# A change to a kernel

A Trainium2 kernel in raw Bass. Each change is traced through the code before it is run; then its result is given, and at the end why.

## The inputs

From the reference program:

~~~python
D_MODEL = 1024
BATCH = 1
SEQ = 256
DEPTH = 2
GRID_W = 64
CTX_LEN = 256
NORM_EPS = 1e-6
ROPE_BASE = 10000.0
DEEPNORM_ALPHA = (2.0 * DEPTH) ** 0.25
DEEPNORM_BETA = (8.0 * DEPTH) ** -0.25
MLA_HEADS = 8
MLA_Q_LORA = 256
MLA_KV_LORA = 128
MLA_NOPE = 64
MLA_ROPE = 32
MLA_V = 64
MLA_SCALE = (MLA_NOPE + MLA_ROPE) ** -0.5
DN_HEADS = 8
DN_HEAD_DIM = 64
DN_WIDTH = DN_HEADS * DN_HEAD_DIM
DN_CONV = 5
DN_CHUNK = 64
GQA_HEADS = 8
GQA_KV_HEADS = 2
GQA_GROUP = GQA_HEADS // GQA_KV_HEADS
GQA_HEAD_DIM = 64
GQA_SCALE = GQA_HEAD_DIM ** -0.5
WINDOW = 128
Q_BLOCK = 128
N_EXPERTS = 64
TOP_K = 8
N_GROUPS = 8
TOPK_GROUPS = 4
EXPERT_DIM = 256
SHARED_DIM = 256
ROUTED_SCALE = 2.5
EXPERT_BLOCK = 128
IN_SIZES = (MLA_Q_LORA, MLA_KV_LORA, MLA_ROPE,
            3 * DN_WIDTH, 2 * DN_HEADS, 2 * DN_HEADS, DN_WIDTH,
            GQA_HEADS * GQA_HEAD_DIM, GQA_KV_HEADS * GQA_HEAD_DIM, GQA_KV_HEADS * GQA_HEAD_DIM,
            3 * D_MODEL)
D_IN = sum(IN_SIZES)
~~~

The reference program's inputs, by name, type and shape:

~~~text
x: float32 [1, 256, 1024]
c: float32 [1, 1024]
ctx: float32 [1, 256, 1024]
c_ctx: float32 [1024]
w_ada: float32 [2, 1024, 6144]
b_ada: float32 [2, 6144]
w_in: float32 [2, 1024, 6336]
mla_q_norm: float32 [2, 256]
mla_kv_norm: float32 [2, 128]
w_uq: float32 [2, 256, 768]
w_ukv: float32 [2, 128, 1024]
dn_conv: float32 [2, 5, 1536]
dn_a_log: float32 [2, 2, 8]
dn_dt_bias: float32 [2, 2, 8]
dn_norm: float32 [2, 64]
gqa_sink: float32 [2, 8]
w_o_mla: float32 [2, 512, 1024]
w_o_dn: float32 [2, 512, 1024]
w_o_gqa: float32 [2, 512, 1024]
w_out: float32 [2, 1024, 1024]
ln1_g: float32 [2, 1024]
ln1_b: float32 [2, 1024]
w_router: float32 [2, 1024, 64]
router_bias: float32 [2, 64]
w_exp_gate: float32 [2, 64, 1024, 256]
w_exp_up: float32 [2, 64, 1024, 256]
w_exp_down: float32 [2, 64, 256, 1024]
w_sh_gate: float32 [2, 1024, 256]
w_sh_up: float32 [2, 1024, 256]
w_sh_down: float32 [2, 256, 1024]
ln2_g: float32 [2, 1024]
ln2_b: float32 [2, 1024]
~~~

## The kernel

This version passes the check below. Parts that the changes do not touch are left out, as marked.

~~~python
from contextlib import ExitStack
import numpy as np
import concourse.bass as bass
from concourse import mybir
F32 = mybir.dt.float32
I32 = mybir.dt.int32
ALU = mybir.AluOpType
ACT = mybir.ActivationFunctionType
AX = mybir.AxisListType
P = 128
D = 1024
KT = D // P
DEPTH = 2
SEG = 256
T = 2 * SEG
NT = T // P
EPS = 1e-6
# ... lines 18 to 20 left out
H = 8
NOPE, ROPE, HD = 64, 32, 64
# ... lines 23 to 29 left out
DW = H * HD
NE, TOPK, NG, TOPG = 64, 8, 8, 4
# ... lines 32 to 49 left out
ZW = 1728
# ... lines 51 to 115 left out
class Chain:
    def __init__(self, eng, sem):
        self.eng, self.sem, self.n = eng, sem, 0
    def add(self, ins):
        ins.then_inc(self.sem, 1)
        self.n += 1
    def sync(self):
        self.eng.wait_ge(self.sem, self.n)
    def run(self, ins):
        self.add(ins)
        self.sync()
def trunk(nc, a, out, depth=DEPTH):
    with ExitStack() as ctx:
# ... lines 129 to 132 left out
        def sem(name):
            if name not in taken:
                taken[name] = shared[len(taken)]
            return taken[name]
        def own_sem(name):
            return ctx.enter_context(nc.semaphore(name))
        X = sb("X", [P, NT, D])
        UT = sb("UT", [P, KT, T])
        CB = sb("CB", [P, NCONST])
        BIG = sb("BIG", [P, 27904 + 3 * 4096])
        AR = BIG[:, 0:27904]
        RING = BIG[:, 27904:27904 + 3 * 4096].rearrange("p (s n) -> p s n", s=3)
        SM = sb("SM", [P, 1040])
        MT = sb("MT", [P, 2, 2, KT])
# ... lines 147 to 152 left out
        PS = ctx.enter_context(nc.psum_tensor("PS", [P, 8, 512], F32))
# ... lines 154 to 157 left out
        def cst(name):
            o, n = CAT[name]
            return CB[:, o:o + n]
        ident = cst("ident")
        def ar(off, *dims):
            n = int(np.prod(dims))
            v = AR[:, off:off + n]
            if len(dims) == 1:
                return v
            names = "abcde"[:len(dims)]
            return v.rearrange(f"p ({' '.join(names)}) -> p {' '.join(names)}", **{c: k for c, k in zip(names[1:], dims[1:])})
        def sm(off, *dims):
            n = int(np.prod(dims))
            v = SM[:, off:off + n]
            if len(dims) == 1:
                return v
            names = "abcde"[:len(dims)]
            return v.rearrange(f"p ({' '.join(names)}) -> p {' '.join(names)}", **{c: k for c, k in zip(names[1:], dims[1:])})
# ... lines 176 to 195 left out
        for l in range(depth):
            for c, (src, _, n) in enumerate(ZCH):
# ... lines 198 to 205 left out
            for b, nm in enumerate(("w_o_mla", "w_o_dn", "w_o_gqa")):
# ... lines 207 to 212 left out
            if l < depth - 1:
                use(("router", l), [(0, *by_k(a["w_router"][l], NE))])
                use(("shgu", l), [(0, *by_k(a["w_sh_gate"][l], FE)), (KT * FE, *by_k(a["w_sh_up"][l], FE))])
                use(("shd", l), [(0, *by_k(a["w_sh_down"][l], D))])
# ... lines 217 to 219 left out
        for n, moves in enumerate(plan):
# ... lines 221 to 223 left out
            base = RING[:, where[key] % 3, off:off + int(np.prod(dims))]
            return base.rearrange("p (k n) -> p k n", k=dims[0])
        def landed(pe, key):
            n = where[key]
            pe.wait_ge(s_slot[n % 3], ready[n])
        s_shared = [own_sem(f"s_shared{i}") for i in range(4)]
        ROUTER = AR[:, 0:KT * T].rearrange("p (k n) -> p k n", k=KT)[:, :, 0:NE]
# ... lines 231 to 239 stand in the diff
        moe_dma = [{k: [own_sem(f"s_moe{l}_{k}{q}") for q in range(2)] for k in ("xg", "sc")} for l in range(depth)]
        moe = {}
        later = {}
        CS = sm(704, KT, 32)
        def ada_product(e, chunk, b, off):
            w = slot(("ada", *chunk), 0, KT, 512)
# ... lines 246 to 262 left out
        def shift_and_scale(e, turned, s):
            for w in range(2):
                dst = MT[:, w].rearrange("p g (i q) -> p i q g", i=2)
                if w:
                    e.tensor_scalar(dst, turned[:, 2:4], 1.0, None, ALU.add).then_inc(s, 1)
                else:
                    e.tensor_copy(dst, turned[:, 0:2]).then_inc(s, 1)
# ... lines 270 to 272 left out
        def modulation(e, l, which, dst, s, segs):
            n = 0
            for i, w in enumerate(which):
                for g in segs:
                    e.dma_start(dst[:, g, i, :], mod_d[l, g:g + 1, w * D:(w + 1) * D].broadcast_to([P, D])).then_inc(s, 16)
# ... lines 278 to 281 left out
        def stage_start():
            s_c, s_ct, s_cs, s_b, s_ps, s_ev, s_rt, s_mt, s_tp, s_te, s_ted = (
                sem(f"s_u0_{x}") for x in ("c", "ct", "cs", "b", "ps", "ev", "rt", "mt", "tp", "te", "ted"))
            s_id, s_x = sem("s_u0_id"), [sem(f"s_u0_x{t}") for t in range(NT)]
            first_loads.update(ident=s_id, x=s_x)
            cr = SM[0:2 * KT, 64:64 + P]
            row = ar(16896, len(ADA_FIRST), P)
            def act(e, ch):
                e.dma_start(cr[0:KT], a["c_ctx"].rearrange("(k p) -> k p", p=P)).then_inc(s_c, 16)
                e.dma_start(cr[KT:2 * KT], a["c"][0].rearrange("(k p) -> k p", p=P)).then_inc(s_c, 16)
                e.wait_ge(s_ct, 1)
                e.activation(CS.rearrange("p k (r g) -> p k r g", g=2), PS[:, 7, 0:2 * KT].rearrange("p (o g k) -> p k o g", o=1, g=2).broadcast_to([P, KT, 16, 2]), ACT.Silu).then_inc(s_cs, 1)
                ada_bias(e, 0, 0, row, s_b)
                e.wait_ge(s_mt, 2)
                for t in range(NT):
                    e.wait_ge(s_tp, 2 * t + 1)
                    for k in range(4):
                        scale, shift = modulated(t, k)
                        m = e.activation(UT[:, k, t * P:(t + 1) * P], PS[:, 2 * t % 4, k * P:(k + 1) * P], ACT.Identity, bias=shift, scale=scale)
                    m.then_inc(s_te, 1)
            def pe(e):
                def turned(t):
                    e.wait_ge(s_x[t], 16)
                    for g in range(2):
                        n = 2 * t + g
                        if n >= 4:
                            e.wait_ge(s_ted if g else s_te, t - 1)
                        for k in range(4):
                            m = e.transpose(PS[:, n % 4, k * P:(k + 1) * P], X[:, t, (4 * g + k) * P:(4 * g + k + 1) * P], ident)
                        m.then_inc(s_tp, 1)
                e.wait_ge(s_id, 16)
                e.wait_ge(s_c, 32)
                e.transpose(PS[:, 7, 0:2 * KT], cr, ident[0:2 * KT, 0:2 * KT]).then_inc(s_ct, 1)
# ... lines 315 to 328 left out
                m.then_inc(s_rt, 1)
                turned(2)
                turned(3)
            def dve(e, ch):
                e.wait_ge(s_b, 64)
                for i in range(len(ADA_FIRST)):
                    e.wait_ge(s_ps, i + 1)
                    e.tensor_tensor(row[:, i], PS[:, 4 + i % 2, 0:P], row[:, i], ALU.add).then_inc(s_ev, 1)
                e.wait_ge(s_rt, 1)
                shift_and_scale(e, turned_rows(PS[:, 6, :]), s_mt)
                e.wait_ge(s_mt, 2)
                for t in range(NT):
                    e.wait_ge(s_tp, 2 * t + 2)
                    for k in range(4, 8):
                        scale, shift = modulated(t, k)
                        m = e.tensor_scalar(UT[:, k, t * P:(t + 1) * P], PS[:, (2 * t + 1) % 4, (k - 4) * P:(k - 3) * P], scale, shift, ALU.mult, ALU.add)
                    m.then_inc(s_ted, 1)
# ... lines 346 to 357 left out
        O_MLA, O_GQA, _ = OT
        DZ = ar(ZW * NT + 4096, NT, DW)
# ... lines 360 to 363 left out
        def stage_z(l, t0):
            s_ps, s_ea, s_ed = (sem(f"s_z_{x}") for x in ("ps", "ea", "ed"))
            s_g, s_ms, s_rt, s_cn, s_tp, s_te, s_pj, s_pe_, s_rq, s_hp, s_he = (
                sem(f"s_ml_{x}") for x in ("g", "ms", "rt", "cn", "tp", "te", "pj", "ev", "rq", "hp", "he"))
            if l == 0:
                s_ute, s_uted = sem("s_u0_te"), sem("s_u0_ted")
            gain = sm(0, 384)
            ss, rt = sm(384, 8), sm(392, 8)
# ... lines 372 to 396 left out
            def act(e, ch):
                e.dma_start(gain[:, 0:256], a["mla_q_norm"][l:l + 1, :].broadcast_to([P, 256])).then_inc(s_g, 16)
                e.dma_start(gain[:, 256:384], a["mla_kv_norm"][l:l + 1, :].broadcast_to([P, 128])).then_inc(s_g, 16)
                def heads_out(i):
                    kind, t = jobs[i]
                    for g in range(2):
                        e.wait_ge(s_hp, 2 * i + g + 1)
                        dst = qT if kind == "q" else kTm
                        e.activation(dst[0:QK, 4 * g:4 * g + 4, t * P:(t + 1) * P],
                                     PS[0:QK, 4 + g, :].rearrange("p (h q) -> p h q", h=4), ACT.Copy, scale=MLA_SCALE if kind == "q" else 1.0).then_inc(s_he, 1)
                def products_out(i):
# ... lines 408 to 411 left out
                    for g in range(2):
                        e.wait_ge(s_pj, 2 * i + g + 1)
                        b = PS[:, 2 + g, :]
                        if kind == "q":
                            e.activation(o[:, 4 * g:4 * g + 4, :], b[:, 0:384].rearrange("p (h n) -> p h n", h=4), ACT.Copy).then_inc(s_pe_, 1)
                        else:
                            kv = b.rearrange("p (h n) -> p h n", h=4)
                            e.activation(o[:, 4 * g:4 * g + 4, 0:NOPE], kv[:, :, 0:NOPE], ACT.Copy)
                            e.activation(V[:, t, 256 * g:256 * (g + 1)].rearrange("p (h n) -> p h n", h=4), kv[:, :, NOPE:], ACT.Copy).then_inc(s_pe_, 1)
                for what, i in order:
                    if what == "z" and i % 2 == 0:
                        c, t, dst, n = items[i]
                        e.wait_ge(s_ps, i + 1)
                        e.activation(ZA[:, t, dst:dst + n], PS[:, 6, 0:n], ACT.Copy).then_inc(s_ea, 1)
                    if what == "norm":
                        e.wait_ge(s_ms, 1)
                        e.activation(rt, ss, ACT.Sqrt).then_inc(s_rt, 1)
                    if what == "turn":
                        for t in range(NT):
                            e.wait_ge(s_tp, t + 1)
                            lo = 0 if t >= t0 else 2
                            e.activation(cT[:, lo:3, t * P:(t + 1) * P],
                                         PS[:, t % 2, lo * P:384].rearrange("p (k q) -> p k q", q=P), ACT.Copy).then_inc(s_te, 1)
# ... lines 435 to 439 left out
            def dve(e, ch):
                cq = [ZA[:, t, Z_CQ:Z_CQ + 256] for t in range(NT)]
                ckv = [ZA[:, t, Z_CKV:Z_CKV + 128] for t in range(NT)]
                def norms():
# ... lines 444 to 451 left out
                    e.wait_ge(s_rt, 1)
# ... lines 453 to 474 left out
                for what, i in order:
                    if what == "z" and i % 2:
                        c, t, dst, n = items[i]
                        e.wait_ge(s_ps, i + 1)
                        e.tensor_copy(ZA[:, t, dst:dst + n], PS[:, 7, 0:n]).then_inc(s_ed, 1)
# ... lines 480 to 483 left out
            def pe(e):
                def product(i):
                    c, t, dst, n = items[i]
# ... lines 487 to 561 left out
        def stage_gqa(l, t0):
            s_sk, s_tp, s_te = (sem(f"s_gq_{x}") for x in ("sk", "tp", "te"))
            groups = [("k", t) for t in range(NT)] + [("q", t) for t in range(t0, NT)]
            def act(e, ch):
                e.dma_start(sm(0, H), a["gqa_sink"][l:l + 1, :].broadcast_to([P, H])).then_inc(s_sk, 16)
                for i, (kind, t) in enumerate(groups):
                    e.wait_ge(s_tp, i + 1)
                    if kind == "k":
                        e.activation(kT2[:, :, t * P:(t + 1) * P], PS[:, i % 4, 0:256].rearrange("p (g q) -> p g q", g=2), ACT.Copy).then_inc(s_te, 1)
                    else:
                        e.activation(qT[:, 0:4, t * P:(t + 1) * P], PS[:, i % 4, :].rearrange("p (g q) -> p g q", g=4), ACT.Copy, scale=GQA_SCALE).then_inc(s_te, 1)
                e.wait_ge(s_sk, 16)
            def pe(e):
                for i, (kind, t) in enumerate(groups):
                    if i >= 4:
                        e.wait_ge(s_te, i - 3)
                    for j in range(2 if kind == "k" else 4):
                        part = KD[:, t, j].rearrange("p r n -> p (r n)") if kind == "k" else ZA[:, t, Z_GQ + j * P:Z_GQ + (j + 1) * P]
                        m = e.transpose(PS[:, i % 4, j * P:(j + 1) * P], part, ident)
                    m.then_inc(s_tp, 1)
            return dict(act=act, pe=pe)
        def stage_attend(l, gqa, t0):
            nm = f"s_at{int(gqa)}_"
            s_sc, s_mx, s_ex, s_es, s_p, s_t, s_pt, s_pv, s_o = (sem(nm + x) for x in ("sc", "mx", "ex", "es", "p", "t", "pt", "pv", "o"))
            steps = [(t, hp) for t in range(t0, NT) for hp in range(H // 2)]
            n = len(steps)
            dst = O_GQA if gqa else O_MLA
# ... lines 589 to 602 left out
            def pair(v, s):
                return v[:, 2 * s % 8:2 * s % 8 + 2]
            def pe(e):
# ... lines 606 to 626 left out
                def turned(s):
# ... lines 628 to 757 left out
        BACK = (1, 0, 3, 2)
        g2, gc, egc, ekg, beta, beg = (sm(64 * i, 2, NT, H) for i in range(6))
        gls = sm(384, NT, 2, 2, 4)
        def half(c):
            return slice(64 * c, 64 * c + 64)
# ... lines 763 to 773 left out
        def stage_dn_prep(l, t0):
            nm = f"s_dp_"
            s_w, s_zp, s_xc, s_cv, s_sl, s_tp, s_te, s_cw, s_ab, s_sq, s_ss, s_rt, s_sc, s_nrm, s_nrp, s_qp, s_qe, s_g, s_gp, s_ga, s_gb, s_gz, s_rv, s_bg, s_dz, s_m, s_cd, s_df, s_e = (
# ... lines 777 to 783 left out
            sq = ar(E0 + 2064, 2, D)
            rt, ss = sm(640, NT, 16), sm(912, NT, 16)
# ... lines 786 to 796 left out
            def act(e, ch):
# ... lines 798 to 837 left out
                for m in range(12 + 2):
# ... lines 839 to 856 left out
                    if m == 12:
                        for i, (t, which) in enumerate(turns):
                            e.wait_ge(s_qp, i + 1)
                            dst = (qTd, kTd)[which]
# ... lines 861 to 872 left out
            def dve(e, ch):
# ... lines 874 to 879 left out
                turned = PS[:, 7, 256:320].rearrange("p (t x h) -> p t x h", t=NT, x=2)
# ... lines 881 to 1034 left out
        O_DN = ar(B0 + 6144, 4, T)
        def o_tile(s, e):
            part = (0, 1, 2, 1)[s]
            return DT[:, e + (2 if s == 3 else 0), part * DW:(part + 1) * DW]
        def stage_dn_scan(l, t0):
# ... lines 1040 to 1094 left out
            def over_heads(v, k=H):
                return v.rearrange("p (o n) -> p o n", o=1).broadcast_to([P, k, v.shape[1]])
# ... lines 1097 to 1107 left out
            def pe(e):
                rev, blk = cst("rev"), cst("blk")
# ... lines 1110 to 1140 left out
                def turned(s):
# ... lines 1142 to 1253 left out
            def act(e, ch):
# ... lines 1255 to 1283 left out
                def v_new(s, k):
                    e.wait_ge(s_wt, 2 * s + k + 1)
                    e.activation(VN, steps(0), ACT.Copy).then_inc(s_vn, 1)
                e.sem_inc(s_e, 2)
                turned_keys(0)
                for s in range(n):
# ... lines 1290 to 1301 left out
                    e.activation(VK.rearrange("p t h n -> p t (h n)"), PS[:, RT:RT + 2, :], ACT.Copy).then_inc(s_vk, 1)
# ... lines 1303 to 1311 left out
            def dve(e, ch):
# ... lines 1313 to 1316 left out
                def gram_tiles(s):
# ... lines 1318 to 1327 left out
                    e.tensor_tensor(w, w, over_heads(first(cst("eye"), 0).rearrange("p a b -> p (a b)"), 2 * H), ALU.add).then_inc(s_n0, 1)
# ... lines 1329 to 1334 left out
                def level_xm(s, v, g):
                    e.wait_ge(s_x[g], 5 * s + v)
                    e.tensor_tensor(flat(XM[:, g]), of_set(XY[g], 0), over_heads(cst(f"lvl{v}")), ALU.mult).then_inc(s_xm[g], 1)
# ... lines 1338 to 1413 left out
            def pool(e, ch):
# ... lines 1415 to 1421 left out
                def first_factors(s):
# ... lines 1423 to 1426 left out
                    e.tensor_tensor(firsts(every(W0), 0), firsts(every(A[s % 2]), 0), over_heads(cst("nlvl0"), 2 * H), ALU.mult).then_inc(s_fm, 1)
                def query_factors(s):
                    if s in outs:
                        if s - 2 in outs:
                            e.wait_ge(s_o2, 4 * (s - 1 - outs[0]))
                        e.tensor_tensor(every(QKD[s % 2]), every(DD), over_heads(cst("tri"), 2 * H), ALU.mult).then_inc(s_dt, 1)
                def state_decay(s, k):
                    e.wait_ge(s_S, 1 + 2 * (2 * s + k))
                    e.tensor_tensor(S2, S, gls[:, s, k].rearrange("p d (j o) -> p d j o", o=1).broadcast_to([P, 2, 4, HD]), ALU.mult).then_inc(s_S2, 1)
                def values(s):
# ... lines 1437 to 1439 left out
                    for u in range(2):
                        for c in range(2):
                            b = c if u == 0 else 1 - c
                            of = heads(s, 0, 2) if u == 0 else VK[:, 0]
                            ch.run(e.tensor_tensor(VB[half(c), b], by_parity(of)[half(c)], per_parity(beta[half(c), u, s]), ALU.mult))
# ... lines 1445 to 1465 left out
                        state_decay(s - 1, 1)
                    if s + 1 < n:
                        factors(s + 1, 1)
                        first_factors(s + 1)
                    values(s)
                    decayed_keys(s)
# ... lines 1472 to 1541 stand in the diff
                ch.add(e.bn_stats(st[:, c, :], X[:, t, c * 512:(c + 1) * 512]))
            ch.sync()
            ch.run(e.bn_aggr(mv, st.rearrange("p a b -> p (a b)")))
            e.tensor_scalar(mv[:, 1:2], mv[:, 1:2], EPS, None, ALU.add).then_inc(s_var, 1)
        def root(e, i, s_var, s_std):
            e.wait_ge(s_var, i + 1)
            e.activation(sm(32 + i, 1), sm(17 + 4 * i, 1), ACT.Sqrt).then_inc(s_std, 1)
        def ln_apply(e, ch, t, i, lnb, s_std):
            mv, rs = sm(16 + 4 * i, 2), sm(48 + i, 1)
            e.wait_ge(s_std, i + 1)
            ch.add(e.reciprocal(rs, sm(32 + i, 1)))
            ch.add(e.scalar_tensor_tensor(out=X[:, t, :], in0=X[:, t, :], scalar=mv[:, 0:1], in1=lnb[:, 0], op0=ALU.subtract, op1=ALU.mult))
            ch.sync()
            ch.run(e.scalar_tensor_tensor(out=X[:, t, :], in0=X[:, t, :], scalar=rs, in1=lnb[:, 1], op0=ALU.mult, op1=ALU.add))
        def stage_merge(l, t0):
            nm = f"s_mg_"
# ... lines 1558 to 1563 stand in the diff
            GM = ar(B0 + 4096 + 4096, 2, 1, D)
            LNB = ar(B0 + 4096 + 6144, 2, D)
            ty = ar(B0, 2, 512)
            up = ar(B0 + 4096 + 8192, 2, D)
            mb, u, tmp = ar(ZW * NT, 2, 2, D), ar(4096, 2, D), ar(ZW * NT + 4096, 2, D)
            n0 = t0 * P
# ... lines 1570 to 1590 stand in the diff
                    for mt in range(KT):
# ... lines 1592 to 1597 stand in the diff
                    e.wait_ge(s_op, KT * (b + 1))
                    e.sem_inc(s_wfree, 1)
                e.wait_ge(s_tm, 3 * KT)
                e.wait_ge(s_mt, 2 * KT)
                w = [slot(("out", l, c), 0, KT, 512) for c in range(2)]
                for ti in range(nt + 1):
                    if ti < nt:
                        t = tiles[ti]
# ... lines 1606 to 1618 left out
                    if ti:
                        j = ti - 1
                        e.wait_ge(s_u, j + 1)
                        for g in range(2):
                            n = 2 * j + g
                            if n >= 4:
                                e.wait_ge(s_te, n - 3)
                            for k in range(4):
# ... lines 1627 to 1640 stand in the diff
                    root(e, i, s_var, s_std)
                    e.wait_ge(s_u, i + 1)
                    if i >= 2:
                        e.wait_ge(s_ud[i % 2], 16 * (i // 2))
                    e.activation(up[:, i % 2, :].rearrange("p (k q) -> p k q", k=KT), u[:, i % 2, :].rearrange("p (q k) -> p k q", k=KT), ACT.Copy).then_inc(s_up, 1)
                    e.wait_ge(s_up, i + 1)
                    e.dma_start(u_d[t * P:(t + 1) * P, :], up[:, i % 2, :]).then_inc(s_ud[i % 2], 16)
                    for g in range(2):
                        e.wait_ge(s_tp, 2 * i + g + 1)
                        e.activation(UT[:, 4 * g:4 * g + 4, t * P:(t + 1) * P],
                                     PS[:, (2 * i + g) % 4, :].rearrange("p (k q) -> p k q", k=4), ACT.Copy).then_inc(s_te, 1)
            def sp(e):
                if l == DEPTH - 1:
                    load_shared(e, l)
            def rows_stored(e):
                for q in range(2):
# ... lines 1657 to 1666 stand in the diff
                    e.tensor_tensor(o, SGb[:, mt, n0:T], PS[:, 2 + i % 2, n0:T], ALU.mult).then_inc(s_tm, 1)
                e.wait_ge(s_ld, 64 if t0 == 0 else 48)
                e.wait_ge(s_next, 64 if t0 == 0 else 32)
                for ti, t in enumerate(tiles):
                    for c in range(2):
                        i = 2 * ti + c
                        e.wait_ge(s_yp, i + 1)
                        o = slice(c * 512, (c + 1) * 512)
                        e.tensor_tensor(ty[:, i % 2, :], PS[:, 4 + i % 4, :], GM[:, t // 2, 0, o], ALU.mult).then_inc(s_ye, 1)
                        e.wait_ge(s_ye, i + 1)
                        ch.run(e.scalar_tensor_tensor(out=X[:, t, o], in0=X[:, t, o], scalar=ALPHA, in1=ty[:, i % 2, :], op0=ALU.mult, op1=ALU.add))
                    ln_stats(e, ch, t, ti, s_var)
                    ln_apply(e, ch, t, ti, LNB, s_std)
                    e.scalar_tensor_tensor(out=tmp[:, ti % 2, :], in0=mb[:, t // 2, 1, :], scalar=1.0, in1=X[:, t, :],
                                           op0=ALU.add, op1=ALU.mult).then_inc(s_t1, 1)
                    e.wait_ge(s_t1, ti + 1)
                    if ti >= 2:
                        e.wait_ge(s_tp, 2 * (ti - 1))
                        e.wait_ge(s_up, ti - 1)
                    e.tensor_tensor(u[:, ti % 2, :], tmp[:, ti % 2, :], mb[:, t // 2, 0, :], ALU.add).then_inc(s_u, 1)
            def pool(e, ch):
                for i in range(KT, 3 * KT):
# ... lines 1689 to 1691 left out
                    mt = i % KT
                    e.tensor_tensor(MT[:, mt, n0:T], MT[:, mt, n0:T], TM[:, i % 2, n0:T], ALU.add).then_inc(s_mt, 1)
            return dict(act=act, pe=pe, dve=dve, pool=pool, sp=sp)
# ... lines 1695 to 1698 left out
        WK = sm(1000, TOPK, NT)
# ... lines 1700 to 1702 left out
        def stage_route(l, t0):
            nm = f"s_ro_"
            s_b, s_lg, s_sc, s_m, s_ct, s_bi, s_be, s_gp, s_sg, s_h, s_hp, s_he, s_yp, s_ye = (
                sem(nm + x) for x in ("b", "lg", "sc", "m", "ct", "bi", "be", "gp", "sg", "h", "hp", "he", "yp", "ye"))
            tiles = range(t0, NT)
            nt = len(tiles)
# ... lines 1709 to 1719 left out
            v12, be12 = sm(274, 2), sm(276, 2)
            DU, DF = (sm(288 + 4 * NT * i, NT, FIXED) for i in range(2))
# ... lines 1722 to 1725 left out
            GS, RK, GMK = (sm(128 + 32 * i, NT, NG) for i in range(3))
# ... lines 1727 to 1733 left out
            def act(e, ch):
                e.dma_start(BIAS, a["router_bias"][l:l + 1, :].broadcast_to([P, NE])).then_inc(s_b, 16)
                e.wait_ge(s_lg, 1)
                e.activation(SC[:, t0:NT], PS[:, 0, t0 * NE:NT * NE].rearrange("p (t n) -> p t n", t=nt), ACT.Sigmoid).then_inc(s_sc, 1)
                for i in range(nt):
                    e.wait_ge(s_gp, i + 1)
                    if i >= 2:
                        e.wait_ge(s_h, i - 1)
                    e.activation(SGs[:, i % 2], PS[:, 2 + i % 2, 0:FE], ACT.Silu)
                    e.activation(UPs[:, i % 2], PS[:, 2 + i % 2, FE:2 * FE], ACT.Copy).then_inc(s_sg, 1)
                    if t0 and i == nt - 1:
                        e.wait_ge(s_bi, 1)
                        e.dma_start(blk_d.rearrange("(p c) o -> p (c o)", c=2), BEI[:, :]).then_inc(s_be, 16)
                    e.wait_ge(s_hp, i + 1)
                    e.activation(HTs[:, i % 2], PS[:, 4, 0:256].rearrange("p (k q) -> p k q", k=2), ACT.Copy).then_inc(s_he, 1)
                    if t0 and i == nt - 1:
                        e.wait_ge(s_be, 16)
                        e.dma_start(EXPERT[:, :], blk_d.rearrange("p o -> o p")).then_inc(s_be, 16)
                    for c in range(2):
                        e.wait_ge(s_yp, 2 * i + c + 1)
                        e.activation(FS[:, t0 + i, c * 512:(c + 1) * 512], PS[:, 5 + c, :], ACT.Copy).then_inc(s_ye, 1)
# ... lines 1755 to 1762 left out
            def pool(e, ch):
                for i in range(nt):
                    e.wait_ge(s_sg, i + 1)
# ... lines 1766 to 1769 left out
            def pe(e):
# ... lines 1771 to 1779 left out
                if last:
                    e.wait_ge(s_shared[0], 16)
# ... lines 1782 to 1788 left out
                if last:
                    for i in range(1, 4):
                        e.wait_ge(s_shared[i], 16)
# ... lines 1792 to 1799 left out
                for i in range(nt + 1):
                    if i < nt:
                        t = t0 + i
                        if i >= 2:
                            e.wait_ge(s_sg, i - 1)
# ... lines 1805 to 2030 left out
        def stage_experts(l, t0):
# ... lines 2032 to 2035 left out
            tiles = range(t0, NT)
# ... lines 2037 to 2159 left out
            def act(e, ch):
                def turned_rows(b):
                    q, per = b % 2, width_of(b) // P
                    e.activation(XT[:, q, 0:per], PS[:, q, 0:width_of(b)].rearrange("p (k n) -> p k n", k=per), ACT.Copy).then_inc(s("xt", q), 1)
                e.wait_ge(s("tr", 0), 1)
                turned_rows(0)
                with e.Fori(0, pairs(e)) as i:
                    for b in range(nb):
                        q = b % 2
                        e.wait_ge(s("gu", q), upto(i, b, nb // 2 + 2))
                        e.wait_ge(s("h", q), upto(i, b))
                        hid = 2 * FE // parts_of(b)
                        e.activation(SGL[:, q, 0:hid], PS[half(0), 2 + q, 0:hid], ACT.Silu).then_inc(s("sg", q), 1)
                        e.wait_ge(s("tr", 1 - q), upto(i, b + 1))
                        e.wait_ge(s("gu", 1 - q), upto(i, b - 1, nb // 2 + 2))
                        turned_rows(b + 1)
                        e.wait_ge(s("ht", q), upto(i, b, 2))
                        e.wait_ge(s("y", q), upto(i, b, nb // 2))
                        e.activation(HT[:, q, 0:2 * slots_of(b)], PS[:, 4, 0:2 * slots_of(b)], ACT.Copy).then_inc(s("hte", q), 1)
                m_["ahead"](e)
                n = pairs(e)
                for q in range(2):
                    e.wait_ge(s("xg", q), upto(n, 2 - q) * 16)
                    ch.run(e.activation(LAST, ident[:, 0:1], ACT.Copy))
                    e.wait_ge(s("sc", q), upto(n, 0) * 16)
                    ch.run(e.activation(LAST, ident[:, 0:1], ACT.Copy))
            def one_hot(e, b, dest, base, x, own):
                q, n = b % 2, slots_of(b)
                e.tensor_tensor(DC[:, t0:NT].rearrange("p (t o) -> p t o", o=1), dest[:, t0:NT, x],
                                base.rearrange("p (t o) -> p t o", o=1).broadcast_to([P, len(tiles), 1]), ALU.subtract).then_inc(s_own, 1)
# ... lines 2190 to 2195 left out
                e.tensor_reduce(ROWS[:, q, 0:n], OH[:, t0:NT, 0:n].rearrange("p t n -> p n t"), AX.X, ALU.add).then_inc(s("oh", q), 1)
# ... lines 2197 to 2199 left out
            def indices(e, b, own):
# ... lines 2201 to 2206 left out
                e.tensor_scalar(IXG[:, col:col + 1], IXV[:, col:col + 1], h * FAR | (h * T - 1), None, ALU.bitwise_and).then_inc(s("ixd", q), 1)
# ... lines 2208 to 2232 left out
            def dve(e, ch):
# ... lines 2234 to 2242 left out
                with e.Fori(0, pairs(e)) as i:
                    for b in range(nb):
# ... lines 2245 to 2251 left out
                        e.tensor_tensor(HB[:, q, 0:n * P].rearrange("p (k c) -> p k c", k=n), pairs_of(SGL[:, q, 0:n * P]), pairs_of(PS[half(1), 2 + q, 0:n * P]), ALU.mult).then_inc(s("h", q), 1)
# ... lines 2253 to 2302 left out
        def stage_combine(l, t0):
            more = l < depth - 1
            nm = f"s_cb_"
            s_ld, s_dg, s_sm, s_dn, s_ad, s_var, s_std, s_x, s_tp, s_te, s_ted, s_out = (
                sem(nm + x) for x in ("ld", "dg", "sm", "dn", "ad", "var", "std", "x", "tp", "te", "ted", "out"))
            NB, KB = 8, 2
            per = TOPK // KB
            s_yr = [sem(f"{nm}yr{i}") for i in range(NB)]
# ... lines 2311 to 2314 left out
            tiles = range(t0, NT)
# ... lines 2316 to 2334 left out
            def sp(e):
                for i, t in enumerate(tiles):
                    for j in range(per):
                        n = i * per + j
                        if n >= NB:
                            if j < 2:
                                e.wait_ge(s_dn, KV * (i - 2) + (KB if j == 0 else KV))
# ... lines 2342 to 2344 left out
            def act(e, ch):
                if nt > 2:
                    diagonals(e, 2)
                for i, t in enumerate(tiles):
                    if i == 1 and nt > 3:
                        diagonals(e, 3)
                    root(e, i, s_var, s_std)
                    if more:
                        for g in range(1 if i == nt - 1 else 2):
                            e.wait_ge(s_tp, 2 * i + g + 1)
                            for k in range(4 * g, 4 * g + 4):
                                scale, shift = modulated(t, k)
                                m = e.activation(UT[:, k, t * P:(t + 1) * P], PS[:, (2 * i + g) % 4, k % 4 * P:(k % 4 + 1) * P], ACT.Identity, bias=shift, scale=scale)
                            m.then_inc(s_te, 1)
                    else:
                        e.wait_ge(s_x, i + 1)
                        e.dma_start(out[0, (t - 2) * P:(t - 1) * P, :], X[:, t, :]).then_inc(s_out, 16)
                if not more:
                    e.wait_ge(s_out, 16 * nt)
            def pe(e):
                def transposes(i):
                    e.wait_ge(s_x, i + 1)
                    for g in range(2):
                        n = 2 * i + g
                        if n >= 4:
                            e.wait_ge(s_te, n - 3)
                        for k in range(4):
                            m = e.transpose(PS[:, n % 4, k * P:(k + 1) * P], X[:, tiles[i], (4 * g + k) * P:(4 * g + k + 1) * P], ident)
                        m.then_inc(s_tp, 1)
                for i in range(nt):
                    e.wait_ge(s_dg, i + 1)
                    if i >= 2:
                        e.wait_ge(s_ad, i - 1)
                    for j in range(1, per):
                        loaded(e, i, j)
                        for k in range(max(KV, KB * j), KB * j + KB):
                            for c in range(2):
                                m = e.matmul(PS[:, 4 + 2 * (i % 2) + c, :], DG[i % 3][:, k - KV], YR[(i * per + j) % NB][:, k % KB, c * 512:(c + 1) * 512], start=k == KV, stop=k == TOPK - 1)
                        m.then_inc(s_sm, 1)
                    if more and i:
                        transposes(i - 1)
                if more:
                    transposes(nt - 1)
            def dve(e, ch):
                def first(i):
                    t = tiles[i]
                    for k in range(KV):
                        if k % KB == 0:
                            loaded(e, i, k // KB)
                        if k:
                            e.wait_ge(s_dn, KV * i + k)
                        e.scalar_tensor_tensor(out=FS[:, t, :], in0=YR[(i * per + k // KB) % NB][:, k % KB, :], scalar=WK[:, k, t:t + 1], in1=FS[:, t, :], op0=ALU.mult, op1=ALU.add).then_inc(s_dn, 1)
                def rest(i):
                    t = tiles[i]
                    e.wait_ge(s_sm, (per - 1) * (i + 1))
                    e.wait_ge(s_dn, KV * (i + 1))
# ... lines 2401 to 2406 left out
                    ch.run(e.scalar_tensor_tensor(out=X[:, t, :], in0=X[:, t, :], scalar=ALPHA, in1=FS[:, t, :], op0=ALU.mult, op1=ALU.add))
# ... lines 2408 to 2411 left out
                for i, t in enumerate(tiles):
# ... lines 2413 to 2417 left out
                if more:
                    e.wait_ge(s_tp, 2 * nt)
                    t = tiles[nt - 1]
                    for k in range(4, 8):
                        scale, shift = modulated(t, k)
                        m = e.tensor_scalar(UT[:, k, t * P:(t + 1) * P], PS[:, (2 * nt - 1) % 4, (k - 4) * P:(k - 3) * P], scale, shift, ALU.mult, ALU.add)
                    m.then_inc(s_ted, 1)
            return dict(act=act, dve=dve, pe=pe, sp=sp)
        def phase(*made):
            taken.clear()
            phases.append([(name, f(*args)) for name, f, *args in made])
        for l in range(depth):
# ... lines 2430 to 2436 stand in the diff
        uses = {"u0": 4, "matt0": 10, "gatt0": 10, "z": len(ZCH) + 1, "dnp": 3, "dns": 1, "mrg": 11, "rt0": 3}
        sent = ended = 0
        met = {}
        def barrier(e, who):
            met[who] = met.get(who, 0) + 1
            e.drain().then_inc(s_bar, 1)
            e.wait_ge(s_bar, 5 * met[who])
        def send(sp, upto):
            nonlocal sent
            for n in range(sent, upto):
                if n >= 3:
                    sp.wait_ge(s_wfree, n - 2)
                for off, src, k, w in plan[n]:
                    dst = RING[:, n % 3, off:off + k * w].rearrange("p (k n) -> p k n", k=k)
                    sp.dma_start(dst, src).then_inc(s_slot[n % 3], 16)
            sent = max(sent, upto)
        chains = {"act": Chain(nc.scalar, s_act), "dve": Chain(nc.vector, s_dve), "pool": Chain(nc.gpsimd, s_pool)}
        def run_phase(e, which, n):
            for name, st in phases[n]:
                if which in st:
                    st[which](e, chains[which]) if which in chains else st[which](e)
                if name[:-1] != "u":
                    barrier(e, which)
        def run_sync(sp, n):
            nonlocal ended
            if n == 0:
                sp.dma_start(CB[:, 0:P], a["const"][:, 0:P]).then_inc(first_loads["ident"], 16)
                send(sp, 3)
                for i in range(4):
                    sp.dma_start(X[:, i, :], (a["ctx"][0], a["x"][0])[i // 2][(i % 2) * P:(i % 2 + 1) * P, :]).then_inc(first_loads["x"][i], 16)
            for name, st in phases[n]:
                if name in stage_of_experts:
                    load_experts(sp, stage_of_experts[name], last_of[stage_of_experts[name]])
                else:
# ... lines 2471 to 2474 left out
                    if name[:-1] == "rt":
                        load_first_experts(sp, int(name[-1]), lambda: st["sp_after"](sp), last_of[int(name[-1])])
                    elif "sp_after" in st:
# ... lines 2478 to 2522 left out
~~~

## The check

Each version is built for the chip and then run in the instruction-level simulator with its race detector on. The run must end, and the outputs must be finite and agree with the reference within bounds. A version can fail by a data race, a semaphore race, a deadlock, NaN or inf, wrong values, a read of memory that it has not written, or a refusal by the build. The simulator fills memory that was never written with NaN and refuses most reads of bytes that still belong to an earlier tile.

## Change 1, to the kernel above

~~~diff
--- before.py
+++ after.py
@@ -231,9 +231,11 @@
         SHARED_GATE = UT[:, :, 0:FE]
         SHARED_UP = X[:, 0:2, :].rearrange("p t (a n) -> p (t a) n", n=FE)
         SHARED_DOWN = CB[:, P:P + 2 * D].rearrange("p (k n) -> p k n", k=2)
+        def load_router_and_down(e, l):
+            e.dma_start(SHARED_DOWN, a["w_sh_down"][l].rearrange("(k p) n -> p k n", p=P)).then_inc(s_shared[3], 16)
+            e.dma_start(ROUTER, a["w_router"][l].rearrange("(k p) n -> p k n", p=P)).then_inc(s_shared[0], 16)
         def load_shared(e, l):
-            e.dma_start(ROUTER, a["w_router"][l].rearrange("(k p) n -> p k n", p=P)).then_inc(s_shared[0], 16)
-            for i, (dst, w) in enumerate(((SHARED_GATE, "w_sh_gate"), (SHARED_UP, "w_sh_up"), (SHARED_DOWN, "w_sh_down"))):
+            for i, (dst, w) in enumerate(((SHARED_GATE, "w_sh_gate"), (SHARED_UP, "w_sh_up"))):
                 e.dma_start(dst, a[w][l].rearrange("(k p) n -> p k n", p=P)).then_inc(s_shared[i + 1], 16)
         phases = []
         MOE = ("oh", "ixp", "ixd", "tr", "xt", "gu", "sg", "h", "ht", "hte", "y", "ye")
@@ -1472,70 +1474,6 @@
                 for k in range(2):
                     state_decay(n - 1, k)
             return dict(act=act, pe=pe, dve=dve, pool=pool)
-        def stage_dn_out(l, t0):
-            s_nw, s_sum, s_sq, s_ss, s_rt, s_z, s_o, s_tp, s_te, s_zn = (sem(f"s_do_{x}") for x in ("nw", "sum", "sq", "ss", "rt", "z", "o", "tp", "te", "zn"))
-            nw = sm(576, HD)
-            ss, rt = sm(640, NT, H), sm(672, NT, H)
-            sq = ar(0, NT, DW)
-            zs = ar(2048, NT, DW)
-            on = ar(4096, NT, DW)
-            tiles = range(t0, NT)
-            nt = len(tiles)
-            def act(e, ch):
-                e.dma_start(nw, a["dn_norm"][l:l + 1, :].broadcast_to([P, HD])).then_inc(s_nw, 16)
-                for t in tiles:
-                    e.activation(zs[:, t], DZ[:, t], ACT.Silu).then_inc(s_z, 1)
-                for i, t in enumerate(tiles):
-                    e.wait_ge(s_sum, i + 1)
-                    e.activation(sq[:, t], PS[:, t, :], ACT.Square).then_inc(s_sq, 1)
-                for i in range(0, nt, 2):
-                    e.wait_ge(s_ss, i // 2 + 1)
-                    e.activation(rt[:, t0 + i:t0 + i + 2], ss[:, t0 + i:t0 + i + 2], ACT.Sqrt).then_inc(s_rt, 1)
-                for i, t in enumerate(tiles):
-                    e.wait_ge(s_tp, i + 1)
-                    e.activation(O_DN[:, :, t * P:(t + 1) * P], PS[:, 4 + i % 2, :].rearrange("p (j q) -> p j q", j=4), ACT.Copy).then_inc(s_te, 1)
-            def dve(e, ch):
-                def over_heads(v):
-                    return v.rearrange("p (h o) -> p h o", o=1).broadcast_to([P, H, HD])
-                def by_head(v):
-                    return v.rearrange("p (h n) -> p h n", n=HD)
-                def rooted(i):
-                    pair = slice(t0 + i, t0 + i + 2)
-                    e.wait_ge(s_rt, i // 2 + 1)
-                    ch.run(e.reciprocal(ss[:, pair], rt[:, pair]))
-                    for t in range(t0 + i, t0 + i + 2):
-                        e.tensor_tensor(by_head(on[:, t]), by_head(on[:, t]), over_heads(ss[:, t, :]), ALU.mult).then_inc(s_o, 1)
-                e.wait_ge(s_nw, 16)
-                for i, t in enumerate(tiles):
-                    e.wait_ge(s_z, i + 1)
-                    e.tensor_tensor(by_head(zs[:, t]), by_head(zs[:, t]), nw.rearrange("p (o n) -> p o n", o=1).broadcast_to([P, H, HD]), ALU.mult).then_inc(s_zn, 1)
-                for i, t in enumerate(tiles):
-                    e.wait_ge(s_sq, i + 1)
-                    ch.add(e.tensor_reduce(ss[:, t], by_head(sq[:, t]), AX.X, ALU.add))
-                    if i % 2:
-                        ch.sync()
-                        pair = slice(t - 1, t + 1)
-                        e.tensor_scalar(ss[:, pair], ss[:, pair], 1.0 / HD, EPS, ALU.mult, ALU.add).then_inc(s_ss, 1)
-                    e.wait_ge(s_zn, i + 1)
-                    ch.add(e.tensor_tensor(on[:, t], PS[:, t, :], zs[:, t], ALU.mult))
-                ch.sync()
-                for i in range(0, nt, 2):
-                    rooted(i)
-            def pe(e):
-                for t in tiles:
-                    for which in range(2):
-                        for c in range(2):
-                            mat, o = (cst("ident"), o_tile(t, c)) if which == 0 else (cst("rev"), o_tile(BACK[t], 1 - c))
-                            m = e.matmul(PS[half(c), t, :], mat[half(c), half(c)], o[half(c)], start=which == 0, stop=which == 1)
-                    m.then_inc(s_sum, 1)
-                for i, t in enumerate(tiles):
-                    e.wait_ge(s_o, i + 1)
-                    if i >= 2:
-                        e.wait_ge(s_te, i - 1)
-                    for j in range(4):
-                        m = e.transpose(PS[:, 4 + i % 2, j * P:(j + 1) * P], on[:, t, j * P:(j + 1) * P], ident)
-                    m.then_inc(s_tp, 1)
-            return dict(act=act, pe=pe, dve=dve)
         def ln_stats(e, ch, t, i, s_var):
             st, mv = sm(0, 2, 6), sm(16 + 4 * i, 2)
             for c in range(2):
@@ -1558,6 +1496,12 @@
             s_gp, s_sg, s_op, s_tm, s_mt, s_ld, s_yp, s_ye, s_var, s_std, s_nx, s_next, s_t1, s_u, s_tp, s_te, s_up = (
                 sem(nm + x) for x in ("gp", "sg", "op", "tm", "mt", "ld", "yp", "ye", "var", "std", "nx", "next", "t1", "u", "tp", "te", "up"))
             s_ud = [sem(f"{nm}ud{i}") for i in range(2)]
+            s_nw, s_sum, s_sq, s_ss, s_rt, s_z, s_o, s_turned, s_dn, s_zn = (sem(f"s_do_{x}") for x in ("nw", "sum", "sq", "ss", "rt", "z", "o", "turned", "dn", "zn"))
+            nw = sm(576, HD)
+            ss, rt = sm(640, NT, H), sm(672, NT, H)
+            sq = ar(0, NT, DW)
+            zs = ar(2048, NT, DW)
+            on = ar(4096, NT, DW)
             MT = ar(0, KT, T)
             TM = ar(4096, 2, T)
             SGb = ar(B0, KT, T)
@@ -1570,21 +1514,39 @@
             tiles = range(t0, NT)
             nt = len(tiles)
             src = (O_MLA, O_DN, O_GQA)
+            def gate_bank(i):
+                return i % 4 if i < KT else i % 2
             def pe(e):
+                for t in tiles:
+                    for which in range(2):
+                        for c in range(2):
+                            mat, o = (cst("ident"), o_tile(t, c)) if which == 0 else (cst("rev"), o_tile(BACK[t], 1 - c))
+                            m = e.matmul(PS[half(c), 4 + t, :], mat[half(c), half(c)], o[half(c)], start=which == 0, stop=which == 1)
+                    m.then_inc(s_sum, 1)
                 for b in range(3):
                     for mt in range(KT):
                         i = b * KT + mt
                         key = ("gate", l, b, mt // 4)
                         landed(e, key)
                         w = slot(key, 0, KT, 512)
-                        if i >= 2:
+                        if i >= KT:
                             e.wait_ge(s_sg, i - 1)
+                        elif i >= 4:
+                            e.wait_ge(s_sg, i - 3)
                         for k in range(KT):
-                            m = e.matmul(PS[:, i % 2, n0:T], w[:, k, (mt % 4) * P:(mt % 4 + 1) * P], UT[:, k, n0:T], start=k == 0, stop=k == KT - 1)
+                            m = e.matmul(PS[:, gate_bank(i), n0:T], w[:, k, (mt % 4) * P:(mt % 4 + 1) * P], UT[:, k, n0:T], start=k == 0, stop=k == KT - 1)
                         m.then_inc(s_gp, 1)
                         if mt % 4 == 3:
                             e.wait_ge(s_gp, i + 1)
                             e.sem_inc(s_wfree, 1)
+                    if b == 0:
+                        for i, t in enumerate(tiles):
+                            e.wait_ge(s_o, i + 1)
+                            for j in range(4):
+                                m = e.transpose(PS[:, 4 + t, j * P:(j + 1) * P], on[:, t, j * P:(j + 1) * P], ident)
+                            m.then_inc(s_turned, 1)
+                    if b == 1:
+                        e.wait_ge(s_dn, nt)
                     key = ("o", l, b)
                     landed(e, key)
                     w = slot(key, 0, 4, D)
@@ -1592,6 +1554,8 @@
                         i = b * KT + mt
                         if i >= 2:
                             e.wait_ge(s_tm, i - 1)
+                        else:
+                            e.wait_ge(s_sg, KT - 1 + i)
                         for k in range(4):
                             m = e.matmul(PS[:, 2 + i % 2, n0:T], w[:, k, mt * P:(mt + 1) * P], src[b][:, k, n0:T], start=k == 0, stop=k == 3)
                         m.then_inc(s_op, 1)
@@ -1627,14 +1591,29 @@
                                 m = e.transpose(PS[:, n % 4, k * P:(k + 1) * P], u[:, j % 2, (4 * g + k) * P:(4 * g + k + 1) * P], ident)
                             m.then_inc(s_tp, 1)
             def act(e, ch):
+                e.dma_start(nw, a["dn_norm"][l:l + 1, :].broadcast_to([P, HD])).then_inc(s_nw, 16)
+                for t in tiles:
+                    e.activation(zs[:, t], DZ[:, t], ACT.Silu).then_inc(s_z, 1)
+                for i, t in enumerate(tiles):
+                    e.wait_ge(s_sum, i + 1)
+                    e.activation(sq[:, t], PS[:, 4 + t, :], ACT.Square).then_inc(s_sq, 1)
                 modulation(e, l, (2,), GM, s_ld, range(t0 // 2, 2))
                 for i, nm_ in enumerate(("ln1_g", "ln1_b")):
                     e.dma_start(LNB[:, i, :], a[nm_][l:l + 1, :].broadcast_to([P, D])).then_inc(s_ld, 16)
+                for i in range(0, nt, 2):
+                    e.wait_ge(s_ss, i // 2 + 1)
+                    e.activation(rt[:, t0 + i:t0 + i + 2], ss[:, t0 + i:t0 + i + 2], ACT.Sqrt).then_inc(s_rt, 1)
                 for i in range(3 * KT):
                     e.wait_ge(s_gp, i + 1)
                     if i >= KT:
                         e.wait_ge(s_tm, i - KT + 1)
-                    e.activation(SGb[:, i % KT, n0:T], PS[:, i % 2, n0:T], ACT.Sigmoid).then_inc(s_sg, 1)
+                    e.activation(SGb[:, i % KT, n0:T], PS[:, gate_bank(i), n0:T], ACT.Sigmoid).then_inc(s_sg, 1)
+                    if i == KT - 1:
+                        for j, t in enumerate(tiles):
+                            e.wait_ge(s_turned, j + 1)
+                            e.activation(O_DN[:, :, t * P:(t + 1) * P], PS[:, 4 + t, :].rearrange("p (j q) -> p j q", j=4), ACT.Copy).then_inc(s_dn, 1)
+                        if l == DEPTH - 1:
+                            load_router_and_down(e, l)
                 e.wait_ge(s_op, 3 * KT)
                 modulation(e, l, (3, 4), mb, s_next, range(t0 // 2, 2))
                 for i, t in enumerate(tiles):
@@ -1657,10 +1636,38 @@
                     e.wait_ge(s_ud[q], 8 * nt)
             later["rows_stored", l] = rows_stored
             def dve(e, ch):
+                def over_heads(v):
+                    return v.rearrange("p (h o) -> p h o", o=1).broadcast_to([P, H, HD])
+                def by_head(v):
+                    return v.rearrange("p (h n) -> p h n", n=HD)
+                def rooted(i):
+                    pair = slice(t0 + i, t0 + i + 2)
+                    e.wait_ge(s_rt, i // 2 + 1)
+                    ch.run(e.reciprocal(ss[:, pair], rt[:, pair]))
+                    for t in range(t0 + i, t0 + i + 2):
+                        e.tensor_tensor(by_head(on[:, t]), by_head(on[:, t]), over_heads(ss[:, t, :]), ALU.mult).then_inc(s_o, 1)
+                e.wait_ge(s_nw, 16)
+                for i, t in enumerate(tiles):
+                    e.wait_ge(s_z, i + 1)
+                    e.tensor_tensor(by_head(zs[:, t]), by_head(zs[:, t]), nw.rearrange("p (o n) -> p o n", o=1).broadcast_to([P, H, HD]), ALU.mult).then_inc(s_zn, 1)
+                for i, t in enumerate(tiles):
+                    e.wait_ge(s_sq, i + 1)
+                    ch.add(e.tensor_reduce(ss[:, t], by_head(sq[:, t]), AX.X, ALU.add))
+                    if i % 2:
+                        ch.sync()
+                        pair = slice(t - 1, t + 1)
+                        e.tensor_scalar(ss[:, pair], ss[:, pair], 1.0 / HD, EPS, ALU.mult, ALU.add).then_inc(s_ss, 1)
+                    e.wait_ge(s_zn, i + 1)
+                    ch.add(e.tensor_tensor(on[:, t], PS[:, 4 + t, :], zs[:, t], ALU.mult))
+                ch.sync()
+                for i in range(0, nt, 2):
+                    rooted(i)
                 for i in range(3 * KT):
                     mt = i % KT
                     e.wait_ge(s_op, i + 1)
                     e.wait_ge(s_sg, i + 1)
+                    if i == KT:
+                        e.wait_ge(s_turned, nt)
                     if i >= KT + 2:
                         e.wait_ge(s_mt, i - KT - 1)
                     o = MT[:, mt, n0:T] if i < KT else TM[:, i % 2, n0:T]
@@ -2430,7 +2437,7 @@
             t0 = 0 if l < DEPTH - 1 else 2
             phase(*([("u0", stage_start)] if l == 0 else []), (f"z{l}", stage_z, l, t0), (f"matt{l}", stage_attend, l, False, t0),
                   (f"gqa{l}", stage_gqa, l, t0), (f"gatt{l}", stage_attend, l, True, t0))
-            phase((f"dnp{l}", stage_dn_prep, l, t0), (f"dns{l}", stage_dn_scan, l, t0), (f"dno{l}", stage_dn_out, l, t0))
+            phase((f"dnp{l}", stage_dn_prep, l, t0), (f"dns{l}", stage_dn_scan, l, t0))
             phase((f"mrg{l}", stage_merge, l, t0), (f"rt{l}", stage_route, l, t0), (f"ex{l}", stage_experts, l, t0), (f"cb{l}", stage_combine, l, t0))
         stage_of_experts = {f"ex{l}": l for l in range(depth)}
         last_of = {l: n for n, l in moe_after.items()}
~~~

### Trace

1. Hunks, in order.
 - Loaders: `load_router_and_down` takes `ROUTER` (s_shared[0]) and `SHARED_DOWN` (s_shared[3]). `load_shared` keeps gate and up (s_shared[1], [2]).
 - `stage_dn_out` is removed.
 - Merge header: ten `s_do_*` names, plus nw, ss, rt, sq, zs, on.
 - - Merge pe: DN sums into banks 4+t, gates over four banks for i < 8, transposes at b=0 behind its gates, wait s_dn at b=1, a wait for products 0 and 1.
 - Merge act: silu, squares, roots, `O_DN` copies, the late load.
 - Merge dve: the DN normalisation, then a wait s_turned at i == KT.
 - Phase list: `dno` is gone.

2. Addresses in AR (floats). sq = 0..2048, zs = 2048..4096, on = 4096..6144. MT = 0..4096 and TM = 4096..5120 lie on top of them. ZW*NT = 6912, so mb = 6912..11008, and DZ = tmp = 11008..13056. SGb = B0..B0+4096, O_DN = B0+6144..B0+8192, GM starts at B0+8192, LNB at B0+10240, up at B0+12288.

3. May dve's MT writes hit sq or zs too early? Both are last read on dve by `tensor_reduce` and by the product into `on`, all under `ch.add`, and `ch.sync()` stands before `rooted`. The MT writes come later in the same queue. The act writes of sq and zs were met through s_sq and s_z. Ordered.

4. May TM overwrite `on` before PE transposes it? The first TM write is i = 8, behind `e.wait_ge(s_turned, nt)`. s_turned is attached to the last transpose of each tile, and matmuls complete in order. Pool touches TM only from KT on, after dve. Ordered.

5. DT, read through `o_tile`, has its definition left out. Suppose it overlaps SGb, GM or LNB. Act waits `s_sum, i + 1` for every tile before the squares, and only then issues the GM and LNB DMAs and the sigmoids. By s_sum = nt all DT reads of PE are complete, so any such overlap is covered. O_DN is written later still. DZ is read by the silus; tmp aliases it, but its dve write comes far behind s_z.

6. Banks, gates i = 0..7. Banks run 0,1,2,3,0,1,2,3. At i = 4 the wait is s_sg >= 1, so gate 0 has been read; at i = 7 it is s_sg >= 4, gate 3. At i = 8 bank 0 was last used by gate 4, and s_sg >= 7 covers it. At i = 9 bank 1 held gate 5, s_sg >= 8. At i = 10 bank 0 held gate 8, s_sg >= 9. At i = 23 bank 1 held gate 21, s_sg >= 22. All exact or stronger.

7. Product banks 2 and 3 for b = 0. Product 0 uses bank 2, last gate 6: the wait is s_sg >= 7. Product 1 uses bank 3, last gate 7: s_sg >= 8. Products from 2 on wait s_tm >= i-1, which frees product i-2. No gate goes to banks 2 or 3 after i = 7, because `gate_bank` returns i % 2 from KT.

8. Banks 4+t. PE sums; act squares after s_sum; dve reads the same bank only after `s_sq, i + 1`, so act and dve do not meet in one bank. Transpose i waits s_o >= i+1. The first s_o follows `ch.sync()` over all `on` products, hence all dve reads and, through s_sq, all act reads. The four transposes then overwrite. Act copies after s_turned. The later output products in 4 + i % 4 come after `e.wait_ge(s_dn, nt)` at b = 1. The two halves of each sum lie in different quadrants, so the start flag of one does not clear the other.

9. Can the engines wait in a ring? PE issues the sums and gates 0..3, then needs s_sg >= 1. Act must first pass s_ss. For nt = 4 dve gives s_ss = 1 and 2 from s_sq alone, together with s_nw, s_z and s_zn, all ahead of it; act reaches the gates. Dve then needs s_rt, which act gives before gate 0. PE finishes gate 7 and waits s_o. Act after gate 7 waits s_turned, which PE gives once s_o arrives. PE product 0 waits s_sg 7, already met. Product 2 needs s_tm 1, from dve after s_op 1 and s_sg 1. At i = 8 act needs s_tm 1 and dve at i = 8 needs s_turned, both earlier. For nt = 2 the pair loop runs once with s_ss = 1. No ring.

10. Ring loads. PE gives per b two s_wfree for gates and one for o, so 9, then two for out: 11, equal to `"mrg": 11`. `uses` had no entry for dno. Whether the left-out lines of `run_sync` name dno cannot be seen.

11. ROUTER at the last layer: columns k*512..k*512+63 of AR 0..4096. sq for t = 2, 3 is 1024..2048 and zs is 3072..4096, so they overlap it at k = 2, 3, 6 and 7. The load is issued by act after s_turned = nt, which follows s_o and hence dve's last reads of both. MT there is written only at columns 256..511, since n0 = 256. Disjoint.

12. SHARED_DOWN overwrites CB from column P on. `cst("rev")` is read by the merge sums, complete at s_sum, before the load. `ident` sits in columns 0..127, as the first load `CB[:, 0:P]` and the constant P offset show. Gate and up still load at the start of merge, into UT columns 0..255 and X tiles 0 and 1. At t0 = 2 merge reads UT from 256 and X tiles 2 and 3; the moved DN code reads neither. The counts match: route waits 16 on each of s_shared[0..3], each raised once.

13. O_DN to PE: src[1] is read after s_dn = nt, with the increment on the copy itself. Act reads ss at `rt` after s_ss; dve's reciprocal into ss waits s_rt. The SM ranges 576..704 do not meet ln_stats at 0..63 or CS at 704.

14. Names: `i` is rebound in the PE transpose loop, but each later loop recomputes it, and `b`, `l` and `t0` survive. `s_turned` and `s_dn` replace tp and te, so they do not hide merge's s_tp and s_te. Operands are unchanged in kind: transposes write fp32 to PSUM, and act and dve read PSUM.

15. Semaphore supply: `shared[len(taken)]` is a list whose length is left out. The last phase gains ten names: merge has 29, route at least 14, combine at least 20, plus whatever experts takes. The scan phase loses ten. Whether the list is long enough cannot be counted from the printed lines; an overrun would stop the build.

16. Weighing: every overlap and bank found is closed by a wait. The riskiest new access is the ROUTER DMA over sq and zs in the last layer, closed by `e.wait_ge(s_turned, j + 1)` in front of `load_router_and_down`. Left open are the semaphore list and unseen sync lines. The forecast is a pass.

Verdict before the run: it passes the check (chance of passing: 84 in 100).

### Result

The version passed the check. It also gave the right result on a Trainium2 chip.

## Why change 1 passed

A near version failed with a data race:

~~~text
RaceCondition: Single-core race (core 0)
WRITE(CB) without proper synchronization with prior op READ(CB) which is PE instruction #10136, but this WRITE is only synchronized with PE instructions through #10129. The current op is SDMA packets on HWDGE queue of SP (qSPDynamicHW) engines 0,1,2,3,4,5,6,7,8,9,10,11,12,13,14,15 (#308 on engine 0).
Prior Instruction I-16157 :  PE Matmult out=[dt.float32@PS_set+3584:[[4096, 64], [1, 512]]] in=[dt.float32@BIG_set+15616:[[40192, 64], [1, 512]], dt.float32@CB_set+640:[[2925, 64], [1, 64]]] start_tensor_calc=False stop_tensor_calc=True tile_size=(64, 64) tile_position=(0, 0) 
[cut]
~~~

From that version to this one:

~~~diff
--- before.py
+++ after.py
@@ -232,8 +232,9 @@
         SHARED_UP = X[:, 0:2, :].rearrange("p t (a n) -> p (t a) n", n=FE)
         SHARED_DOWN = CB[:, P:P + 2 * D].rearrange("p (k n) -> p k n", k=2)
-        def load_router(e, l):
+        def load_router_and_down(e, l):
+            e.dma_start(SHARED_DOWN, a["w_sh_down"][l].rearrange("(k p) n -> p k n", p=P)).then_inc(s_shared[3], 16)
             e.dma_start(ROUTER, a["w_router"][l].rearrange("(k p) n -> p k n", p=P)).then_inc(s_shared[0], 16)
         def load_shared(e, l):
-            for i, (dst, w) in enumerate(((SHARED_GATE, "w_sh_gate"), (SHARED_UP, "w_sh_up"), (SHARED_DOWN, "w_sh_down"))):
+            for i, (dst, w) in enumerate(((SHARED_GATE, "w_sh_gate"), (SHARED_UP, "w_sh_up"))):
                 e.dma_start(dst, a[w][l].rearrange("(k p) n -> p k n", p=P)).then_inc(s_shared[i + 1], 16)
         phases = []
@@ -1613,5 +1614,5 @@
                             e.activation(O_DN[:, :, t * P:(t + 1) * P], PS[:, 4 + t, :].rearrange("p (j q) -> p j q", j=4), ACT.Copy).then_inc(s_dn, 1)
                         if l == DEPTH - 1:
-                            load_router(e, l)
+                            load_router_and_down(e, l)
                 e.wait_ge(s_op, 3 * KT)
                 modulation(e, l, (3, 4), mb, s_next, range(t0 // 2, 2))
~~~

The change drops the `dno` stage, and with it the barrier that separated the DN sums from the merge stage. In the last layer SP issues `load_shared` in merge's `sp`, with no wait before it. PE meanwhile reads `rev` from `CB` for those sums.

`SHARED_DOWN` is `CB[:, P:P + 2 * D]`, columns 128 to 2175. The near version still loaded it in `load_shared`. Its message names a write to `CB` by the SP queue against a PE read at `CB_set+640`, inside those columns. The output offset 3584 is 7 × 512, bank 7, which is `PS[half(c), 4 + t, :]` for t = 3. The write was ordered only through PE #10129, and the read is #10136.

This version moves that DMA into `load_router_and_down`, which act issues after `e.wait_ge(s_turned, j + 1)` for every tile. The transposes behind `s_turned` follow the `rev` matmuls in PE's queue, and the TensorE page has matmuls complete in program order. Act itself also waited `s_sum` for every tile. `ident` lies in columns 0 to 127 and stays intact.

The same point covers `ROUTER`, whose columns overlap `sq` and `zs`: `s_turned` follows `s_o`, which follows dve's last reads of both.

The deciding rule, that a DMA may overwrite bytes that another engine's instructions read only after those reads are waited for, comes from the message and the code.

The trace in hindsight. The forecast was right. Step 12 decided it: it put `SHARED_DOWN` over `rev` and closed the overlap by the completed sums, the very pair the near version's message names. Step 11 closed the companion overlap of `ROUTER` with `sq` and `zs`. Steps 6 and 7 recount correctly: gate 23 waits for 22, product 0 for 7, product 1 for 8. So do the 11 ring releases in step 10 and the 29 names in step 15.

Steps 5, 10 and 15 rested in part on left-out lines: where `DT` lies, the rest of `run_sync`, and the length of `shared`. The pass settles that none of these stops this version in the simulator; the chip run gave the right result as well.

To carry over. When a stage is merged into the next and its barrier goes, list every DMA that another queue issues at the start of the later stage, and check its destination against what the moved code still reads, constants included.
